# A change to a kernel

A Trainium2 kernel in Tile. Each change is traced through the code before it is run; then its result is given, and at the end why.

## The inputs

From the reference program:

~~~python
D_MODEL = 1024
BATCH = 1
SEQ = 512
DEPTH = 2
N_MIXERS = 2
N_LAYERS_A = (DEPTH + 1) // 2
N_LAYERS_B = DEPTH // 2
A_HEADS = 4
A_QK_DIM = D_MODEL // (2 * A_HEADS)
A_V_DIM = D_MODEL // A_HEADS
A_CHUNK = 128
A_HQ = A_HEADS * A_QK_DIM
A_HV = A_HEADS * A_V_DIM
A_IN_COLS = 2 * A_HQ + 2 * A_HV + 2 * A_HEADS
B_HEADS = 8
B_HEAD_DIM = D_MODEL // (2 * B_HEADS)
B_V_DIM = 2 * B_HEAD_DIM
B_ROT_DIM = B_HEAD_DIM // 4
ROPE_THETA = 500000.0
Q_BLOCK = 128
B_IN_COLS = 3 * D_MODEL
N_EXPERTS = 16
N_GROUPS = 4
EXPERTS_PER_GROUP = N_EXPERTS // N_GROUPS
TOP_K = 2
D_EXPERT = 512
MOE_BLOCK = 128
EPS = 1e-6
kernel_name = "hybrid_mlstm_diffattn_grouped_moe"
_drawn_inputs = setup_inputs
def setup_inputs(seed: int = 0) -> dict:
    key = jax.random.key(seed)
    ks = jax.random.split(key, 24)
    f32 = jnp.float32
    nrm = lambda k, shape, s: jax.random.normal(k, shape, f32) * s
    offs = jax.random.randint(ks[2], (BATCH, 1), 0, 4096, dtype=jnp.int32)
    positions = offs + jnp.arange(SEQ, dtype=jnp.int32)[None, :]
    f_bias = jnp.linspace(3.0, 6.0, A_HEADS, dtype=f32)[None, :] + nrm(ks[8], (N_LAYERS_A, A_HEADS), 0.1)
    i_bias = nrm(ks[9], (N_LAYERS_A, A_HEADS), 0.1)
    return {
        "x": nrm(ks[0], (BATCH, SEQ, D_MODEL), 1.0),
        "c": nrm(ks[1], (BATCH, D_MODEL), 1.0),
        "positions": positions,
        "norm1": 1.0 + nrm(ks[3], (DEPTH, D_MODEL), 0.02),
        "norm2": 1.0 + nrm(ks[4], (DEPTH, D_MODEL), 0.02),
        "w_ada": nrm(ks[5], (DEPTH, D_MODEL, 6 * D_MODEL), 0.5 * D_MODEL ** -0.5),
        "b_ada": nrm(ks[6], (DEPTH, 6 * D_MODEL), 0.02),
        "a_w_in": nrm(ks[7], (N_LAYERS_A, D_MODEL, A_IN_COLS), D_MODEL ** -0.5),
        "a_b_if": jnp.concatenate([i_bias, f_bias], axis=-1),
        "a_h_norm": 1.0 + nrm(ks[10], (N_LAYERS_A, A_HV), 0.02),
        "a_w_out": nrm(ks[11], (N_LAYERS_A, A_HV, D_MODEL), A_HV ** -0.5),
        "b_w_in": nrm(ks[12], (N_LAYERS_B, D_MODEL, B_IN_COLS), D_MODEL ** -0.5),
        "b_q_norm": 1.0 + nrm(ks[13], (N_LAYERS_B, B_HEAD_DIM), 0.02),
        "b_k_norm": 1.0 + nrm(ks[14], (N_LAYERS_B, B_HEAD_DIM), 0.02),
        "b_lam_q1": nrm(ks[15], (N_LAYERS_B, B_HEAD_DIM), 0.1),
        "b_lam_k1": nrm(ks[16], (N_LAYERS_B, B_HEAD_DIM), 0.1),
        "b_lam_q2": nrm(ks[17], (N_LAYERS_B, B_HEAD_DIM), 0.1),
        "b_lam_k2": nrm(ks[18], (N_LAYERS_B, B_HEAD_DIM), 0.1),
        "b_o_norm": 1.0 + nrm(ks[19], (N_LAYERS_B, B_V_DIM), 0.02),
        "b_w_out": nrm(ks[20], (N_LAYERS_B, D_MODEL, D_MODEL), D_MODEL ** -0.5),
        "w_router": nrm(ks[21], (D_MODEL, N_EXPERTS), D_MODEL ** -0.5),
        "router_bias": nrm(ks[22], (N_EXPERTS,), 0.01),
        "moe_w_gu": nrm(ks[23], (DEPTH, N_EXPERTS, D_MODEL, 2 * D_EXPERT), D_MODEL ** -0.5),
        "moe_w_down": nrm(jax.random.fold_in(key, 99), (DEPTH, N_EXPERTS, D_EXPERT, D_MODEL), D_EXPERT ** -0.5),
    }
def setup_inputs(seed=0):
    import zlib
    import numpy as np
    out = dict(_drawn_inputs(seed))
    spreads = {}
    factors = {'norm1': 2.78,
     'a_h_norm': 3.254,
     'b_q_norm': 8.0,
     'b_k_norm': 8.0,
     'b_lam_q1': 2.977,
     'b_lam_k1': 3.399,
     'b_lam_q2': 3.238,
     'b_lam_k2': 4.015,
     'b_o_norm': 5.079}
    for name, (base, spread) in spreads.items():
        noise = np.random.default_rng([zlib.crc32(name.encode()), seed]).standard_normal(out[name].shape)
        drawn = base * np.exp(spread * noise) if base else spread * noise
        out[name] = __import__('jax').numpy.asarray(drawn.astype(out[name].dtype))
    for name, factor in factors.items():
        out[name] = (out[name] * factor).astype(out[name].dtype)
    return out
~~~

## The kernel

This version passes the check below. Parts that the changes do not touch are left out, as marked.

~~~python
import math
from contextlib import ExitStack
from itertools import chain
import numpy as np
import concourse.bass as bass
import concourse.tile as tile
from concourse import mybir
from concourse.bass import ds
from concourse._compat import with_exitstack
F32 = mybir.dt.float32
F32R = mybir.dt.float32r
BF16 = mybir.dt.bfloat16
I32 = mybir.dt.int32
AF = mybir.ActivationFunctionType
ALU = mybir.AluOpType
AX = mybir.AxisListType
PSUM = bass.MemoryType.PSUM
DRAM = bass.MemoryType.DRAM
P = 128
S = 512
D = 1024
NT = S // P
NK = D // P
EPS = 1e-6
NEG = -1e30
AH = 4
ADV = 256
AQK = 512
BH = 8
BHD = 64
ROPE_HALF = 8
ROPE_THETA = 500000.0
NE = 16
EPG = 4
DE = 512
OOB = 1 << 20
N_RAW = 3
N_RAW2 = 7
N_RAW3 = 3
MAGIC = 12582912.0
# ... lines 41 to 44 left out
def trunk(ctx, tc, x, c, positions, norm1, norm2, w_ada, b_ada, a_w_in, a_b_if, a_h_norm, a_w_out,
# ... lines 46 to 48 left out
    V, A, T, G, SP = nc.vector, nc.scalar, nc.tensor, nc.gpsimd, nc.sync
    const = ctx.enter_context(tc.tile_pool(name="const", bufs=1))
    raws = ctx.enter_context(tc.tile_pool(name="raws", bufs=N_RAW))
    wsp = ctx.enter_context(tc.tile_pool(name="wsp", bufs=3))
    small = ctx.enter_context(tc.tile_pool(name="small", bufs=2))
    dram = ctx.enter_context(tc.tile_pool(name="dram", bufs=1, space=DRAM))
    ps_mm = ctx.enter_context(tc.tile_pool(name="ps_mm", bufs=4, space=PSUM))
    ps_y = ctx.enter_context(tc.tile_pool(name="ps_y", bufs=2, space=PSUM))
    ps_t = ctx.enter_context(tc.tile_pool(name="ps_t", bufs=2, space=PSUM))
    def mm_tile(name):
        return ps_mm.tile([P, 512], F32, tag="mm", name=name)
    def y_tile(name):
        return ps_y.tile([P, 512], F32, tag="y", name=name)
    def t_tile(name):
        return ps_t.tile([P, 512], F32, tag="t", name=name)
    queue = []
    clock = [0, 0]
    def later(delay, fn):
        clock[1] += 1
        queue.append((clock[0] + delay * 1.5, clock[1], fn))
    def run_first():
        first = min(queue, key=lambda q: q[:2])
        queue.remove(first)
        first[2]()
    def step(most=2):
        clock[0] += 1
        for _ in range(most):
            if queue and min(q[0] for q in queue) <= clock[0]:
                run_first()
    def drain():
        while queue:
            clock[0] = max(clock[0], min(q[0] for q in queue))
            run_first()
    live = {}
    def take(what, most):
        while live.get(what, 0) >= most:
            run_first()
        live[what] = live.get(what, 0) + 1
    def give(what):
        live[what] -= 1
    xt = []
    for t in range(NT):
        x_t = const.tile([P, D], F32, name=f"x{t}")
        SP.dma_start(x_t, x[0, t * P:(t + 1) * P, :])
        xt.append(x_t)
    jp = const.tile([P, P], F32, name="jp")
    G.iota(jp, pattern=[[1, P]], base=0, channel_multiplier=-1, allow_small_or_imprecise_dtypes=True)
    ident = const.tile([P, P], F32, name="ident")
    V.tensor_scalar(ident, jp, 0.0, None, op0=ALU.is_equal)
    before = const.tile([P, P], BF16, name="before")
    V.tensor_scalar(before, jp, 0.0, None, op0=ALU.is_gt)
    maskT = const.tile([P, P], F32, name="maskT")
    V.tensor_scalar(maskT, jp, 0.0, NEG, op0=ALU.is_lt, op1=ALU.mult)
    maskW = const.tile([P, S], F32, name="maskW")
    V.memset(maskW[:, 0:S - P], 0.0)
    V.tensor_scalar(maskW[:, S - P:], jp, 0.0, NEG, op0=ALU.is_gt, op1=ALU.mult)
    ones_b = const.tile([P, P], BF16, name="ones_b")
    V.memset(ones_b, 1.0)
    ones_f = const.tile([P, P], F32, name="ones_f")
    V.memset(ones_f, 1.0)
    nhalf = const.tile([P, 16], F32, name="nhalf")
    V.memset(nhalf, -0.5)
    upto_f = const.tile([P, P], F32, name="upto_f")
    V.tensor_scalar(upto_f, jp, 0.0, None, op0=ALU.is_ge)
    with tc.tile_pool(name="start", bufs=1) as start:
        vrow = start.tile([P, P], F32, name="vrow")
# ... lines 115 to 117 left out
        vrow2 = start.tile([16, P], F32, name="vrow2")
        A.dma_start(vrow2, norm2.rearrange("l (r p) -> (l r) p", p=P))
        pv = t_tile("pv")
        T.transpose(pv[:, 0:120], vrow[0:120, :], ident[0:120, 0:120])
        T.transpose(pv[:, 128:144], vrow2, ident[0:16, 0:16])
    vcol = const.tile([P, 144], F32, name="vcol")
# ... lines 124 to 128 left out
    cact = const.tile([P, NK], F32, name="cact")
    A.activation(cact, vcol[:, 96:104], AF.Silu)
    wrt = const.tile([P, NK, NE], F32, name="wrt")
    rbias = const.tile([P, NE], F32, name="rbias")
    eidx = const.tile([P, 2, NE], F32, name="eidx")
    left = const.tile([P, EPG, EPG], F32, name="left")
    jidx = const.tile([1, 8, NE], F32, name="jidx")
    val = const.tile([P, NT, 2, 2], I32, name="val")
    marks = const.tile([P, NT, 2, 3], F32, name="marks")
    slot = const.tile([P, P], F32, name="slot")
    lists, h2ds, yds = [], [], []
    for l in range(2):
        lists.append(dram.tile([S * NE, 2], I32, name=f"list{l}"))
        h2ds.append(dram.tile([S, D], F32, name=f"h2d{l}"))
        yds.append(dram.tile([2 * S, D], F32, name=f"yd{l}"))
    def moe_constants():
        fill = room[0].tile([P, P], I32, name="fill")
        G.memset(fill, OOB)
        G.dma_start(wrt, w_router.rearrange("(k p) e -> p k e", p=P))
        G.dma_start(rbias, router_bias.rearrange("(o e) -> o e", o=1).to_broadcast([P, NE]))
        G.iota(eidx, pattern=[[0, 2], [1, NE]], base=0, channel_multiplier=0, allow_small_or_imprecise_dtypes=True)
        G.iota(left, pattern=[[1, EPG], [-1, EPG]], base=0, channel_multiplier=0, allow_small_or_imprecise_dtypes=True)
        V.tensor_scalar(left, left, 0.0, None, op0=ALU.is_gt)
        G.iota(jidx, pattern=[[1, 8], [0, NE]], base=0, channel_multiplier=0, allow_small_or_imprecise_dtypes=True)
        G.iota(val[:, :, :, 0], pattern=[[2 * P, NT], [1, 2]], base=0, channel_multiplier=2)
        G.iota(val[:, :, :, 1], pattern=[[P, NT], [0, 2]], base=0, channel_multiplier=1)
        small_ints = dict(allow_small_or_imprecise_dtypes=True)
        G.iota(marks[:, :, :, 0], pattern=[[1, NT], [0, 2]], base=1, channel_multiplier=0, **small_ints)
        G.iota(marks[:, :, :, 1], pattern=[[0, NT], [1, 2]], base=0, channel_multiplier=2, **small_ints)
        G.iota(marks[:, :, :, 2], pattern=[[0, NT], [0, 2]], base=0, channel_multiplier=1, **small_ints)
        G.iota(slot, pattern=[[1, P]], base=0, channel_multiplier=0, **small_ints)
        for l in range(2):
            G.dma_start(lists[l].rearrange("(p f) two -> p (f two)", p=P), fill)
    def load(src, a, n, name, where=None):
        pool, tag, bufs = where or (raws, "raw", N_RAW)
        raw = pool.tile([P, a, n], F32, tag=tag, name=name, bufs=bufs)
        SP.dma_start(raw, src)
        return raw
    def split(raw, a, n, name):
        hi = wsp.tile([P, a, n], F32R, tag="whi", name=name + "h")
        lo = wsp.tile([P, a, n], F32R, tag="wlo", name=name + "l")
        A.activation(hi, raw, AF.Copy)
        V.tensor_tensor(lo, raw, hi.bitcast(F32), op=ALU.subtract)
        return hi, lo
    def triple(p0, p1, xh, xl, hi, lo, first, last):
        hi, lo = hi.rearrange("p o n -> p (o n)"), lo.rearrange("p o n -> p (o n)")
        T.matmul(p0, xh, hi[:, 0:512], start=first, stop=False)
        T.matmul(p1, xh, hi[:, 512:], start=first, stop=False)
        T.matmul(p0, xh, lo[:, 0:512], start=False, stop=False)
        T.matmul(p1, xh, lo[:, 512:], start=False, stop=False)
        T.matmul(p0, xl, hi[:, 0:512], start=False, stop=last)
        T.matmul(p1, xl, hi[:, 512:], start=False, stop=last)
    wk = lambda w: w.rearrange("(k p) n -> p k n", p=P)
    room = [None, 2, []]
    mod = const.tile([P, 2, 6, NK], F32, name="mod")
    def ada(l, j):
        if room[2]:
            room[2].pop()()
        acc = room[0].tile([P, D], F32, tag="acc", name=f"acc{l}{j}", bufs=room[1])
        for ch in range(4):
# ... lines 189 to 200 left out
    def ada_sums(l, j, acc):
        ps = t_tile(f"psada{l}{j}")
        for k in range(NK):
            T.matmul(ps[:, k:k + 1], acc[:, k * P:(k + 1) * P], ones_f[:, 0:1], start=True, stop=True)
        V.tensor_tensor(mod[:, l, j], ps[:, 0:NK], badc[:, l, j], op=ALU.add)
    def ada_half(l, hf, where):
        accs = []
        for i, j in enumerate((1, 0)):
            acc = room[0].tile([P, D], F32, tag="acc", name=f"acc{l}{j}{hf}", bufs=2)
# ... lines 210 to 221 left out
        def sums():
            ps = t_tile(f"psada{l}{hf}")
            for i in range(2):
                for k in range(4):
                    T.matmul(ps[:, (1 - i) * 4 + k:(1 - i) * 4 + k + 1], accs[i][:, k * P:(k + 1) * P],
                             ones_f[:, 0:1], start=True, stop=True)
            c4 = slice(hf * 4, hf * 4 + 4)
            V.tensor_tensor(mod[:, l, 0:2, c4], ps[:, 0:8].rearrange("p (j k) -> p j k", j=2), badc[:, l, 0:2, c4],
                            op=ALU.add)
        return sums
    def modulation_parts(l):
        for i, j in (((0, 2), (0, 3), (0, 4), (0, 5), (1, 0), (1, 1)), ((1, 2), (1, 3), (1, 4), (1, 5)))[l]:
            yield from ada(i, j)
    def modscale(l, j, nrm, name):
        a = small.tile([P, NK], F32, tag="modscale", name=name, bufs=4)
        V.tensor_scalar(a, mod[:, l, j], 1.0, None, op0=ALU.add)
        V.tensor_tensor(a, a, nrm, op=ALU.mult)
        return a
    def rowbcast(dst, col):
        for hf in range(2):
            ps = t_tile("psrow")
            for k in range(4):
                T.transpose(ps[:, k * P:(k + 1) * P], col[:, hf * 4 + k:hf * 4 + k + 1].to_broadcast([P, P]), ident)
            A.activation(dst[:, hf * 512:(hf + 1) * 512], ps, AF.Copy)
    def rstd_of(src, ncol, count, name):
        r = small.tile([P, ncol], F32, tag=f"rstd{ncol}", name=name, bufs=4)
        V.tensor_scalar(r, src, 1.0 / count, EPS, op0=ALU.mult, op1=ALU.add)
        G.tensor_tensor(r, r, nhalf[:, 0:ncol], op=ALU.pow)
        return r
    def normed(t, xn, name, on=V):
        ss = small.tile([P, 1], F32, tag="ss", name="ss" + name, bufs=4)
        A.activation(xn, xt[t], AF.Square, accum_out=ss)
        r = rstd_of(ss, 1, D, "r" + name)
        if on is A:
            A.activation(xn, xt[t], AF.Copy, scale=r)
        else:
            on.tensor_scalar(xn, xt[t], r, None, op0=ALU.mult)
        return xn
    def normed_T(l, pool):
        xn4 = pool.tile([P, NT, D + 4], F32, tag="xn", name=f"xn4{l}")
        xT = pool.tile([P, NK, S], F32, tag="xnT", name=f"xnT{l}")
# ... lines 263 to 275 left out
    def modulated(l, xT, hhi, hlo, kts=range(NK)):
        k0, k1 = kts[0], kts[-1] + 1
        a1 = small.tile([P, NK], F32, tag="modscale", name=f"a1_{l}{k0}", bufs=4)
        V.tensor_scalar(a1[:, k0:k1], mod[:, l, 1, k0:k1], 1.0, None, op0=ALU.add)
        V.tensor_tensor(a1[:, k0:k1], a1[:, k0:k1], n1c[:, l, k0:k1], op=ALU.mult)
        sh = mod[:, l, 0]
        for kt in kts:
            V.tensor_scalar(xT[:, kt], xT[:, kt], a1[:, kt:kt + 1], sh[:, kt:kt + 1], op0=ALU.mult, op1=ALU.add)
            A.activation(hhi[:, kt], xT[:, kt], AF.Copy)
            V.tensor_tensor(hlo[:, kt], xT[:, kt], hhi[:, kt].bitcast(F32), op=ALU.subtract)
    def rows_to_T(row, t, dhi, dlo, name):
        for hf in range(2):
            ps = t_tile(f"{name}{hf}")
            for k in range(4):
                kt = hf * 4 + k
                T.transpose(ps[:, k * P:(k + 1) * P], row[:, kt * P:(kt + 1) * P], ident)
            pv3 = ps.rearrange("p (k t) -> p k t", k=4)
            dh = dhi[:, hf * 4:hf * 4 + 4, t * P:(t + 1) * P]
            A.activation(dh, pv3, AF.Copy)
            V.tensor_tensor(dlo[:, hf * 4:hf * 4 + 4, t * P:(t + 1) * P], pv3, dh.bitcast(F32), op=ALU.subtract)
    def strip(w, col0, name, mix, n=512):
        a = 1024 // n
        for k0 in range(0, NK, 2 * a):
            raw = load(wk(w[k0 * P:(k0 + 2 * a) * P, col0:col0 + n]), 2 * a, n, f"{name}w{k0}")
            for k in (0, a):
                yield k0 + k, split(raw[:, k:k + a], a, n, f"{name}s{k0 + k}")
                next(mix, None)
    def proj_rows(hhi, hlo, w, col0, evac, name, mix, n=512):
        ps = [mm_tile(f"{name}p{t}")[:, 0:n] for t in range(NT)]
        for kt0, (hi, lo) in strip(w, col0, name, mix, n):
# ... lines 306 to 317 left out
        ps = [mm_tile(f"{name}p{h}") for h in range(4)]
        for kt0, (hi, lo) in strip(w, col0, name, mix):
# ... lines 320 to 329 left out
    def residual(t, n0, ps, grow):
        tmp = small.tile([P, 512], F32, tag="restmp", name="restmp", bufs=1)
        V.tensor_tensor(tmp, ps, grow[:, n0:n0 + 512], op=ALU.mult)
        V.tensor_tensor(xt[t][:, n0:n0 + 512], xt[t][:, n0:n0 + 512], tmp, op=ALU.add)
    def out_proj(l, half, grow, hi, lo, w_out, mods, done):
        ts = (2 * half, 2 * half + 1)
        ps = {(t, n): mm_tile(f"po{l}{t}{n}") for t in ts for n in range(2)}
        parts = {}
        def products(t, kt):
            triple(ps[t, 0], ps[t, 1], hi[:, kt, t * P:(t + 1) * P], lo[:, kt, t * P:(t + 1) * P],
                   *parts[kt], kt == 0, kt == NK - 1)
            if kt == NK - 1:
                for n in range(2):
                    residual(t, n * 512, ps[t, n], grow)
                done(t)
            step()
        for ch in range(4):
# ... lines 347 to 358 left out
    def mlstm(outer, mods):
        w_in = a_w_in[0]
        hhi = outer.tile([P, NK, S], F32R, tag="hhi", name="hhi")
        hlo = outer.tile([P, NK, S], F32R, tag="hlo", name="hlo")
        with ExitStack() as st:
            pool = st.enter_context(tc.tile_pool(name="mls", bufs=1))
# ... lines 365 to 368 left out
            def second_half():
                sums = ada_half(0, 1, ((pool, "h8", 2), (pool, "h8", 2), None, None))
                yield
                sums()
                modulated(0, xT, hhi, hlo, range(4, 8))
                yield
            wg_raw = pool.tile([P, NK, 2 * AH], F32, name="wg_raw")
            G.dma_start(wg_raw, wk(w_in[:, 3072:3080]))
            bif = pool.tile([P, 2 * AH], F32, name="bif")
            G.dma_start(bif, a_b_if[0:1, :].to_broadcast([P, 2 * AH]))
            hn = pool.tile([P, D], F32, name="hn")
            G.dma_start(hn, a_h_norm[0:1, :].to_broadcast([P, D]))
            later(12, moe_constants)
            gt = lambda name: pool.tile([P, NT, AH], F32, name=name)
            NCH = NT * AH
            av, wv, ie, dec, enm, nm, b, bl = (gt(n) for n in ("av", "wv", "ie", "dec", "enm", "nm", "b", "bl"))
            as4 = lambda ps, o: ps[:, o:o + NCH].rearrange("p (t h) -> p t h", t=NT)
            def gates_split():
                wg = pool.tile([P, NK, 4 * AH], F32R, name="wg")
                G.tensor_copy(wg[:, :, 0:8], wg_raw)
                G.tensor_tensor(wg[:, :, 8:16], wg_raw, wg[:, :, 0:8].bitcast(F32), op=ALU.subtract)
                later(8, lambda: gates_logits(wg))
            def gates_logits(wg):
                psg = t_tile("psg")
                for kt in range(NK):
                    T.matmul(psg[0:16], wg[:, kt], hhi[:, kt], start=kt == 0, stop=False)
                    T.matmul(psg[0:16], wg[:, kt], hlo[:, kt], start=False, stop=kt == NK - 1)
                gT = pool.tile([16, S], F32, name="gT")
                A.activation(gT, psg[0:16], AF.Copy)
                later(2, lambda: gates_turn(gT))
            def gates_turn(gT):
# ... lines 400 to 403 left out
                ga = pool.tile([P, NT, 2 * AH], F32, name="ga")
# ... lines 405 to 418 left out
            def gates_sums(ig, lf):
                psb = t_tile("psb")
                lf2 = lf.rearrange("p t h -> p (t h)")
                T.matmul(psb[:, 0:NCH], upto_f, lf2, start=True, stop=True)
                T.matmul(psb[:, NCH:2 * NCH], ones_f, lf2, start=True, stop=True)
                V.tensor_copy(b, as4(psb, 0))
                V.tensor_copy(bl, as4(psb, NCH))
                V.tensor_tensor(av, ig, b, op=ALU.subtract)
                later(3, gates_rows)
            def gates_rows():
                psa = t_tile("psa")
                T.transpose(psa[0:NCH, 0:P], av.rearrange("p t h -> p (t h)"), ident)
                ar = pool.tile([NCH, P], F32, name="ar")
                cm = pool.tile([NCH, P], F32, name="cm")
                V.tensor_copy(ar, psa[0:NCH, 0:P])
                V.tensor_tensor_scan(cm, ar, ar, NEG, op0=ALU.max, op1=ALU.max)
                later(3, lambda: gates_cols(cm))
            def gates_cols(cm):
# ... lines 437 to 440 left out
                mp = pool.tile([P, NT + 1, AH], F32, name="mp")
# ... lines 442 to 457 left out
            qT = pool.tile([P, AH, S], F32, tag="qT", name="qT")
            kT = pool.tile([P, AH, S], F32, tag="kT", name="kT")
# ... lines 460 to 465 left out
            va = pool.tile([P, NT, AH, ADV + 1], F32, tag="xn", name="va")
            V.memset(va[:, :, :, ADV:ADV + 1], 1.0)
            hrows = [pool.tile([P, 2, D], F32, tag="h8", name=f"hrow{q}", bufs=2) for q in range(2)]
            hrow = lambda t: hrows[t // 2][:, t % 2]
            core = pool.tile([P, NK, S], F32, tag="xnT", name="core").rearrange("p k s -> p (k s)")
            W = 2 * (ADV + 1)
# ... lines 472 to 476 left out
            def prep(g, i):
# ... lines 478 to 483 left out
                dT = pool.tile([P, 2, P], F32, tag="dT", name=f"dT{g}{i}", bufs=2)
                V.tensor_tensor(dT, ps[:, 0:2 * P].rearrange("p (h t) -> p h t", h=2),
                                maskT[:, None, :].to_broadcast([P, 2, P]), op=ALU.add)
                if i:
                    qis[g, i] = pool.tile([P, 2, P], F32, tag="qi", name=f"qi{g}{i}", bufs=2)
# ... lines 489 to 495 left out
                sTs[g, i] = pool.tile([P, 2, P], F32, tag="sT", name=f"sT{g}{i}", bufs=3)
                V.tensor_tensor(sTs[g, i], py[:, 0:2 * P].rearrange("p (h t) -> p h t", h=2), dT, op=ALU.mult)
            def kprep(g, i):
                take("kws", 2)
                kw[g, i] = kws[len(kw) % 2]
                ps = t_tile(f"k{g}{i}")
                for n in range(2):
                    T.transpose(ps[:, n * P:(n + 1) * P], kT[:, 2 * g + n, cs[i]], ident)
                for n in range(2):
                    V.tensor_scalar(kw[g, i][:, n], ps[:, n * P:(n + 1) * P], wv[:, i, 2 * g + n:2 * g + n + 1], None,
                                    op0=ALU.mult)
            def numer(g, i):
# ... lines 508 to 515 left out
                r = pool.tile([P, 2], F32, tag="r2", name=f"r2{g}{i}", bufs=2)
# ... lines 517 to 520 left out
                ss = pool.tile([P, 2], F32, tag="ss2", name=f"ss2{g}{i}", bufs=2)
                for n in range(2):
                    junk = pool.tile([P, ADV], BF16, tag="jk", name=f"jk{i}{n}", bufs=1)
# ... lines 524 to 528 left out
                gate(g, i)
            def gate(g, i):
                ready[g, i] = ready.get((g, i), 0) + 1
                if ready[g, i] == 2:
                    hr = hrow(i)[:, g * 512:(g + 1) * 512].rearrange("p (h d) -> p h d", h=2)
                    V.tensor_tensor(hr, hr, nums[i][:, :, 0:ADV], op=ALU.mult)
            def update(g, i):
                give("kws")
                for n in range(2):
                    h = 2 * g + n
                    pn = y_tile(f"c{i}{h}")
                    T.matmul(pn[:, 0:ADV + 1], kw[g, i][:, n], va[:, i, h], start=True, stop=True)
                    if i == 0:
                        V.tensor_copy(cst[:, h], pn[:, 0:ADV + 1])
                    else:
                        V.scalar_tensor_tensor(cst[:, h], cst[:, h], dec[:, i, h:h + 1], pn[:, 0:ADV + 1],
                                               op0=ALU.mult, op1=ALU.add)
            def pair(g):
                for i in range(NT):
                    later(1 + 4 * i, lambda i=i: prep(g, i))
                    later(5 + 4 * i, lambda i=i: numer(g, i))
                    if i < NT - 1:
                        later(2 + 4 * i, lambda i=i: kprep(g, i))
                        later(6 + 4 * i, lambda i=i: update(g, i))
            def evac_v(t, ps, s):
                A.activation(va[:, t, 2 * s:2 * s + 2, 0:ADV], ps.rearrange("p (h d) -> p h d", h=2), AF.Copy)
            def evac_o(t, ps, s):
                hr = hrow(t)[:, s * 512:(s + 1) * 512]
                A.activation(hr, ps, AF.Sigmoid)
                V.tensor_tensor(hr, hr, hn[:, s * 512:(s + 1) * 512], op=ALU.mult)
                gate(s, t)
# ... lines 560 to 569 left out
            h2hi = outer.tile([P, NK, S], F32R, tag="hhi", name="h2hi")
            h2lo = outer.tile([P, NK, S], F32R, tag="hlo", name="h2lo")
# ... lines 572 to 578 left out
    def rope_tables(pool):
        pos_i = pool.tile([P, NT], I32, name="pos_i")
        G.dma_start(pos_i, positions[0, :].rearrange("(t p) -> p t", p=P))
        pos = pool.tile([P, NT], F32, name="pos")
        V.tensor_copy(pos, pos_i)
        freq = pool.tile([P, ROPE_HALF], F32, name="freq")
# ... lines 585 to 587 left out
        ang, n, r, q = (pool.tile(shape, F32, name=nm) for nm in ("ang", "nturn", "rem", "quad"))
# ... lines 589 to 601 left out
    def attention(outer, mods):
# ... lines 603 to 605 left out
        hhi = outer.tile([P, NK, S], F32R, tag="hhi", name="hhi1")
        hlo = outer.tile([P, NK, S], F32R, tag="hlo", name="hlo1")
        with ExitStack() as st:
            pool = st.enter_context(tc.tile_pool(name="att", bufs=1))
# ... lines 610 to 612 left out
            lamv = pool.tile([P, 4, BHD], F32, name="lamv")
            for i, v in enumerate((b_lam_q1, b_lam_k1, b_lam_q2, b_lam_k2)):
                G.dma_start(lamv[:, i], v[0:1, :].to_broadcast([P, BHD]))
            lam2 = pool.tile([P, 2], F32, name="lam2")
            nlam = pool.tile([P, 1], F32, name="nlam")
# ... lines 618 to 623 left out
            onr = pool.tile([P, 1], F32, name="onr")
# ... lines 625 to 627 left out
            for nm, w in (("q", b_q_norm), ("k", b_k_norm)):
                wr = pool.tile([P, R2], F32, name=f"wr{nm}")
                G.dma_start(wr, w[0:1, 0:R2].to_broadcast([P, R2]))
                wc = pool.tile([P, 1], F32, name=f"wc{nm}")
# ... lines 632 to 634 left out
                tab = pool.tile([P, NT, 2 * R2], F32, name=f"tab{nm}")
# ... lines 636 to 643 left out
            qT = pool.tile([P, BH, S], F32, tag="xnT", name="qTb")
            kT = pool.tile([P, BH, S], F32, name="kTb")
            v = pool.tile([P, NT, D + 4], F32, tag="xn", name="vb")
            orow = [pool.tile([P, BH, P], F32, name=f"orow{j}") for j in range(NT)]
            oss = pool.tile([P, NT, BH], F32, name="oss")
            pending = [BH] * NT
            def evac_qk(t, ps, dst, tab, wc, h0, nh):
                ng, n = 2 * nh, nh * P
                take("qrow", 4)
                row = pool.tile([P, 512], F32, tag="qrow", name="qrow", bufs=4)[:, 0:n]
                sq = pool.tile([P, 512], F32, tag="p1", name="qsq", bufs=3)[:, 0:n]
                ss = pool.tile([P, 8], F32, tag="qss", name="qss", bufs=3)[:, 0:ng]
# ... lines 656 to 661 left out
                rot = pool.tile([P, 8, R2], F32, tag="rot", name="rot", bufs=2)[:, 0:ng]
# ... lines 663 to 667 left out
                def turn():
                    give("qrow")
                    pt = t_tile("qkT")[:, 0:n]
                    for h in range(nh):
                        T.transpose(pt[:, h * P:(h + 1) * P], row[:, h * P:(h + 1) * P], ident)
                    A.activation(dst[:, h0:h0 + nh, t * P:(t + 1) * P], pt.rearrange("p (h t) -> p h t", h=nh),
                                 AF.Copy, scale=wc)
                later(6, turn)
            def scores(j, h):
# ... lines 677 to 680 left out
                mx = pool.tile([P, 6], F32, tag="mx", name=f"mx{j}{h}", bufs=4)
                for cc in range(2):
# ... lines 683 to 686 left out
                    p = pool.tile([P, S], F32, tag=f"p{cc}", name=f"p{j}{h}{cc}", bufs=3)
# ... lines 688 to 699 left out
            def probs_T(j, h, p0, mx):
                take("aT", 2)
                give("p0")
                n = (j + 1) * P
                pt = t_tile(f"aT{j}{h}")
                for kb in range(j + 1):
                    T.transpose(pt[:, kb * P:(kb + 1) * P], p0[:, kb * P:(kb + 1) * P], ident)
                aT = pool.tile([P, S], F32, tag="aT", name=f"aTs{j}{h}", bufs=2)
                A.activation(aT[:, 0:n], pt[:, 0:n], AF.Copy)
                later(2, lambda: values(j, h, aT, mx))
            def values(j, h, aT, mx):
# ... lines 711 to 717 left out
                junk = pool.tile([P, P], BF16, tag="ojk", name="ojk")
# ... lines 719 to 722 left out
            def heads(js, hs, gap):
                for n, (j, h) in enumerate((j, h) for j in js for h in hs):
                    later(1 + gap * n, lambda j=j, h=h: scores(j, h))
# ... lines 726 to 734 left out
            ohi = outer.tile([P, NK, S], F32R, tag="hhi", name="ohi")
            olo = outer.tile([P, NK, S], F32R, tag="hlo", name="olo")
            def heads_to_T(j):
                r = rstd_of(oss[:, j], BH, P, f"ors{j}")
                V.tensor_tensor(orow[j], orow[j], r[:, :, None].to_broadcast([P, BH, P]), op=ALU.mult)
                later(3, lambda: heads_turn(j))
            def heads_turn(j):
                for hf in range(2):
# ... lines 743 to 747 left out
                    o32 = pool.tile([P, S], F32, tag="aT", name="o32", bufs=2)
# ... lines 749 to 759 left out
    def ranks(pool, dst, v, n):
        shape = [P, n, EPG, EPG]
        other, own = v[:, :, None, :].to_broadcast(shape), v[:, :, :, None].to_broadcast(shape)
        gt, eq = (pool.tile(shape, F32, tag=f"{nm}{n}", name=nm, bufs=1) for nm in ("gt", "eq"))
        V.tensor_tensor(eq, other, own, op=ALU.is_equal)
        V.tensor_tensor(gt, other, own, op=ALU.is_gt)
        V.tensor_tensor(eq, eq, left[:, None].to_broadcast(shape), op=ALU.mult)
        V.tensor_tensor(gt, gt, eq, op=ALU.add)
        V.tensor_reduce(dst, gt, axis=AX.X, op=ALU.add)
    def route(l, ahead, pool, h2d, lst_d):
        arow, srow = (pool.tile([P, D], F32, name=n) for n in ("arow", "srow"))
        rowbcast(arow, modscale(l, 4, n2c[:, l], f"a2_{l}"))
        rowbcast(srow, mod[:, l, 3])
        gw = ahead.tile([P, 2, NT], F32, name="gw")
        lst = ahead.tile([P, NE, 2], I32, name="lst")
        count = ahead.tile([1, NE], F32, name="count")
        eid = ahead.tile([P, 2, NT], F32, name="eid")
        pk = ahead.tile([P, 2, NT], F32, name="pk")
        ohb = pool.tile([P, NT, NE], BF16, name="ohb")
        xgs = [ahead.tile([P, D], F32, name=f"xg{i}") for i in range(2)]
        psr, psl = {}, []
        g4 = lambda v: v.rearrange("p t (g e) -> p (t g) e", e=EPG)
        def tile_done(t):
            h2 = pool.tile([P, D], F32, name=f"h2{t}") if t < 2 else xgs[t - 2]
            normed(t, h2, f"e{l}{t}", A)
            on = G if t < 2 else V
            on.tensor_tensor(h2, h2, arow, op=ALU.mult)
            on.tensor_tensor(h2, h2, srow, op=ALU.add)
            later(2, lambda: turn(t, h2))
        def turn(t, h2):
            h2T = pool.tile([P, NK, P], F32, tag="h2T", name=f"h2T{t}", bufs=2)
# ... lines 791 to 801 left out
        def logits(t, h2T):
            if t % 2 == 0:
                psr[t // 2] = y_tile(f"psr{t}")
            o = psr[t // 2][:, (t % 2) * NE:(t % 2 + 1) * NE]
            for kt in range(NK):
                T.matmul(o, h2T[:, kt], wrt[:, kt], start=kt == 0, stop=kt == NK - 1)
            if t % 2:
                choose(t // 2)
        def choose(q):
            r3 = lambda n: pool.tile([P, 2, NE], F32, tag=n, name=n, bufs=2)
# ... lines 812 to 816 left out
            gs = pool.tile([P, 2, 4], F32, tag="gs", name="gs", bufs=2)
            grk = pool.tile([P, 2, 4], F32, tag="grk", name="grk", bufs=2)
# ... lines 819 to 826 left out
        def place(q, sc, ohs, tmp):
# ... lines 828 to 840 left out
            for k, oh in enumerate(ohs):
                told = pool.tile([P, 2, 3, NE], BF16, tag="told", name="told", bufs=2)
# ... lines 843 to 846 left out
                for n in range(2):
                    hot = pool.tile([P, P], BF16, tag="hot", name="hot", bufs=4)
# ... lines 849 to 854 left out
            rt = pool.tile([P, 2], F32, tag="rt", name="rt", bufs=2)
# ... lines 856 to 865 left out
        def fill_list(ps):
            ls = pool.tile([P, 3, NE], F32, name="ls")
            le = pool.tile([P, NE], F32, name="le")
            lf = pool.tile([P, NE, 2], F32, name="lf")
            V.tensor_copy(ls, ps[:, 0:3 * NE].rearrange("p (c e) -> p c e", c=3))
            V.tensor_scalar(le, ls[:, 0], 0.0, float(OOB), op0=ALU.is_equal, op1=ALU.mult)
            for i, n in enumerate((2 * P, P)):
                V.scalar_tensor_tensor(lf[:, :, i], ls[:, 0], float(n), ls[:, 1 + i], op0=ALU.mult, op1=ALU.add)
                V.scalar_tensor_tensor(lf[:, :, i], lf[:, :, i], float(-n), le, op0=ALU.add, op1=ALU.add)
            V.tensor_copy(lst, lf)
        def fill_lists():
            dst_f = ahead.tile([P, 2, NT], F32, name="dst_f")
            dst = ahead.tile([P, 2, NT], I32, name="dst")
            V.scalar_tensor_tensor(dst_f, pk, float(NE), eid, op0=ALU.mult, op1=ALU.add)
            V.tensor_copy(dst, dst_f)
            scat = []
            for t in range(NT):
                for k in range(2):
                    si = G.indirect_dma_start(
                        out=lst_d[:, :], out_offset=bass.IndirectOffsetOnAxis(ap=dst[:, k, t:t + 1], axis=0),
                        in_=val[:, t, k], in_offset=None)
                    for o in scat:
                        tc.declare_no_dep(si.ins, o.ins, reason="each assignment has a slot of its own")
                    scat.append(si)
        return tile_done, xgs, gw, lst, count, fill_lists
    def overflow_blocks(pool, count):
        nb = pool.tile([1, NE], F32, name="nb")
        cum = pool.tile([1, NE], F32, name="cum")
        gt = pool.tile([1, NE], F32, name="gt")
        V.tensor_scalar(nb, count, float(P), None, op0=ALU.is_gt)
        for q in (2, 3):
            V.tensor_scalar(gt, count, float(q * P), None, op0=ALU.is_gt)
            V.tensor_tensor(nb, nb, gt, op=ALU.add)
        V.tensor_tensor_scan(cum, ones_f[0:1, 0:NE], nb, 0.0, op0=ALU.mult, op1=ALU.add)
        le = pool.tile([1, 8, NE], F32, name="le")
        V.tensor_tensor(le, cum[:, None, :].to_broadcast([1, 8, NE]), jidx, op=ALU.is_le)
        eb = pool.tile([1, 2, 8], F32, name="eb")
        V.tensor_reduce(eb[:, 0], le, axis=AX.X, op=ALU.add)
        V.tensor_tensor(le, le, nb[:, None, :].to_broadcast([1, 8, NE]), op=ALU.mult)
        V.tensor_reduce(eb[:, 1], le, axis=AX.X, op=ALU.add)
        V.scalar_tensor_tensor(eb[:, 1], eb[:, 1], -1.0, jidx[:, :, 0], op0=ALU.mult, op1=ALU.add)
        V.tensor_scalar(eb[:, 1], eb[:, 1], 1.0, None, op0=ALU.add)
        ebi = pool.tile([1, 17], I32, name="ebi")
        V.tensor_copy(ebi[:, 0:16], eb.rearrange("p a b -> p (a b)"))
        V.tensor_copy(ebi[:, 16:17], cum[:, NE - 1:NE])
        return ebi
    def moe(l, pool, ahead, far, grow, xgs, gw, lst, count, fill_lists):
        h2d, yd, lst_d = h2ds[l], yds[l], lists[l]
        turn = [0]
        def where():
            i = turn[0] % (N_RAW + N_RAW2 + N_RAW3)
            turn[0] += 1
            return None if i in (1, 4, 7) else (far, "raw3", N_RAW3) if i >= N_RAW + N_RAW2 else (ahead, "raw2", N_RAW2)
        def gather_T(itok, xg, nm):
            G.indirect_dma_start(out=xg, out_offset=None, in_=h2d[:, :],
                                 in_offset=bass.IndirectOffsetOnAxis(ap=itok, axis=0),
                                 bounds_check=S - 1, oob_is_err=False)
            xhi = pool.tile([P, NK, P], F32R, tag="xhi", name="xhi" + nm, bufs=2)
            xlo = pool.tile([P, NK, P], F32R, tag="xlo", name="xlo" + nm, bufs=2)
            rows_to_T(xg, 0, xhi, xlo, "xT" + nm)
            return xhi, xlo, mm_tile("pg" + nm), mm_tile("pu" + nm)
        def gate_up(state, gu, chunks, nm):
            xhi, xlo, pg, pu = state
            for ch in chunks:
                raw = load(gu(ch), 2, D, f"gu{nm}{ch}", where())
                for k in range(2):
                    kt = ch * 2 + k
                    hi, lo = split(raw[:, k:k + 1], 1, D, f"gus{nm}{kt}")
                    triple(pg, pu, xhi[:, kt], xlo[:, kt], hi, lo, kt == 0, kt == NK - 1)
        def activate(state, nm):
            _, _, pg, pu = state
            act = pool.tile([P, DE], F32, tag="act", name="act" + nm, bufs=2)
            A.activation(act, pg, AF.Silu)
            V.tensor_tensor(act, act, pu, op=ALU.mult)
            return act
        def act_T(act, nm):
            ahi = pool.tile([P, 4, P], F32R, tag="ahi", name="ahi" + nm, bufs=2)
            alo = pool.tile([P, 4, P], F32R, tag="alo", name="alo" + nm, bufs=2)
            ps = t_tile("aT" + nm)
            for k in range(4):
                T.transpose(ps[:, k * P:(k + 1) * P], act[:, k * P:(k + 1) * P], ident)
            pv3 = ps.rearrange("p (k t) -> p k t", k=4)
            A.activation(ahi, pv3, AF.Copy)
            V.tensor_tensor(alo, pv3, ahi.bitcast(F32), op=ALU.subtract)
            return ahi, alo
        def project_down(ahi, alo, down, irow, nm):
            py = [y_tile("py0" + nm), y_tile("py1" + nm)]
            for ch in range(2):
                raw = load(down(ch), 2, D, f"dn{nm}{ch}", where())
                for k in range(2):
                    kt = ch * 2 + k
                    hi, lo = split(raw[:, k:k + 1], 1, D, f"dns{nm}{kt}")
                    triple(py[0], py[1], ahi[:, kt], alo[:, kt], hi, lo, kt == 0, kt == 3)
            yo = pool.tile([P, D], F32, tag="yo", name="yo" + nm, bufs=2)
            for n in range(2):
                A.activation(yo[:, n * 512:(n + 1) * 512], py[n], AF.Copy)
            G.tensor_tensor(yo, yo, grow, op=ALU.mult)
            return G.indirect_dma_start(out=yd[:, :], out_offset=bass.IndirectOffsetOnAxis(ap=irow, axis=0),
                                        in_=yo, in_offset=None, bounds_check=2 * S - 1, oob_is_err=False)
        def gu_of(e):
            return lambda ch: wk(moe_w_gu[l, e, ch * 256:(ch + 1) * 256, :])
        def down_of(e):
            return lambda ch: wk(moe_w_down[l, e, ch * 256:(ch + 1) * 256, :])
        scat = []
        cur = gather_T(lst[:, 0, 1:2], xgs[0], "e0")
        gate_up(cur, gu_of(0), (0, 1), "e0")
        for e in range(NE):
            nxt = gather_T(lst[:, e + 1, 1:2], xgs[(e + 1) % 2], f"e{e + 1}") if e + 1 < NE else None
            gate_up(cur, gu_of(e), (2, 3), f"e{e}")
            act = activate(cur, f"e{e}")
            if nxt:
                gate_up(nxt, gu_of(e + 1), (0,), f"e{e + 1}")
            aT = act_T(act, f"e{e}")
            if nxt:
                gate_up(nxt, gu_of(e + 1), (1,), f"e{e + 1}")
            si = project_down(*aT, down_of(e), lst[:, e, 0:1], f"e{e}")
            for o in scat:
                tc.declare_no_dep(si.ins, o.ins, reason="each assignment has a row of its own")
            scat.append(si)
            cur = nxt
            if e == 0:
                fill_lists()
                ebi = overflow_blocks(pool, count)
        nblk = nc.values_load(ebi[0:1, 16:17], min_val=0, max_val=7)
        lov = pool.tile([P, 2], I32, name="lov")
        blk = lst_d.rearrange("(b s e) two -> b s e two", b=NT, e=NE)
        with tc.For_i(0, nblk, 1) as j:
            er = SP.value_load(ebi[0:1, ds(j, 1)], min_val=0, max_val=NE - 1)
            br = SP.value_load(ebi[0:1, ds(j + 8, 1)], min_val=1, max_val=NT - 1)
            SP.dma_start(lov, blk[ds(br, 1), :, ds(er, 1), :].rearrange("b s e two -> (b s e) two"))
            cur = gather_T(lov[:, 1:2], xgs[0], "o")
            gate_up(cur, lambda ch: wk(moe_w_gu[l, ds(er, 1), ch * 256:(ch + 1) * 256, :].rearrange(
                "o k n -> (o k) n")), (0, 1, 2, 3), "o")
            project_down(*act_T(activate(cur, "o"), "o"),
                         lambda ch: wk(moe_w_down[l, ds(er, 1), ch * 256:(ch + 1) * 256, :].rearrange(
                             "o k n -> (o k) n")), lov[:, 0:1], "o")
        for t in range(NT):
            yk = raws.tile([P, 2, D], F32, tag="raw", name=f"yk{t}")
            SP.dma_start(yk, yd[t * 2 * P:(t + 1) * 2 * P, :].rearrange("(p k) d -> p k d", k=2))
            for k in range(2):
                A.activation(yk[:, k], yk[:, k], AF.Copy, scale=gw[:, k, t:t + 1])
                V.tensor_tensor(xt[t], xt[t], yk[:, k], op=ALU.add)
            if l == 1:
                SP.dma_start(out[0, t * P:(t + 1) * P, :], xt[t])
    def dump():
        for t in range(NT):
            SP.dma_start(out[0, t * P:(t + 1) * P, :], xt[t])
    def layer(l, w_out, st):
        with tc.tile_pool(name=f"outer{l}", bufs=1, side="right") as outer:
            grow = lambda: outer.tile([P, D], F32, tag="grow", name=f"grow{l}")
            mods = modulation_parts(l)
            mixer = (mlstm, attention)[l](outer, mods)
            hi, lo = next(mixer)
            g1 = grow()
            rowbcast(g1, mod[:, l, 2])
            todo = []
            out_proj(l, 0, g1, hi, lo, w_out, mods, todo.append)
            for _ in chain(mods, mixer):
                pass
            while room[2]:
                room[2].pop()()
            ahead = st.enter_context(tc.tile_pool(name=f"ahead{l}", bufs=1))
            gm = ahead.tile([P, D], F32, name="growm")
            rowbcast(gm, mod[:, l, 5])
            with tc.tile_pool(name=f"rt{l}", bufs=1, side="right") as pool:
# ... lines 1031 to 1035 left out
        if upto > 2 * l + 1:
            pool = st.enter_context(tc.tile_pool(name=f"moe{l}", bufs=1))
            far = st.enter_context(tc.tile_pool(name=f"far{l}", bufs=1, side="right"))
# ... lines 1039 to 1046 left out
_INS = ['x', 'c', 'positions', 'norm1', 'norm2', 'w_ada', 'b_ada', 'a_w_in', 'a_b_if', 'a_h_norm', 'a_w_out',
        'b_w_in', 'b_q_norm', 'b_k_norm', 'b_lam_q1', 'b_lam_k1', 'b_lam_q2', 'b_lam_k2', 'b_o_norm', 'b_w_out',
        'w_router', 'router_bias', 'moe_w_gu', 'moe_w_down']
_OUTS = [((1, 512, 1024), 'float32')]
def kernel(**inputs):
# ... lines 1052 to 1055 left out
    for name in _INS:
        a = np.ascontiguousarray(inputs[name])
        arrays[f"in_{name}_dram"] = a
        args.append(nc.dram_tensor(f"in_{name}_dram", a.shape, mybir.dt.from_np(a.dtype), kind="ExternalInput").ap())
    for i, (shape, dtype) in enumerate(_OUTS):
        dt = mybir.dt.from_np(np.dtype(dtype))
        args.append(nc.dram_tensor(f"out_{i}_dram", shape, dt, kind="ExternalOutput").ap())
# ... lines 1063 to 1068 left out
~~~

## The check

Each version is built for the chip and then run in the instruction-level simulator with its race detector on. The run must end, and the outputs must be finite and agree with the reference within bounds. A version can fail by a data race, a semaphore race, a deadlock, NaN or inf, wrong values, a read of memory that it has not written, or a refusal by the build. The simulator fills memory that was never written with NaN and refuses most reads of bytes that still belong to an earlier tile. Tile gives a tile its slot at its first write; tiles of one tag take their slots in the order in which the code first writes them, while other ready work may be reordered; a deadlock over slots is found when the kernel is built.

## Change 1, to the kernel above

~~~diff
--- before.py
+++ after.py
@@ -136,11 +136,12 @@
     val = const.tile([P, NT, 2, 2], I32, name="val")
     marks = const.tile([P, NT, 2, 3], F32, name="marks")
     slot = const.tile([P, P], F32, name="slot")
-    lists, h2ds, yds = [], [], []
+    lists, h2ds, yds, gwds = [], [], [], []
     for l in range(2):
         lists.append(dram.tile([S * NE, 2], I32, name=f"list{l}"))
         h2ds.append(dram.tile([S, D], F32, name=f"h2d{l}"))
         yds.append(dram.tile([2 * S, D], F32, name=f"yd{l}"))
+        gwds.append(dram.tile([2 * S, 1], F32, name=f"gwd{l}"))
     def moe_constants():
         fill = room[0].tile([P, P], I32, name="fill")
         G.memset(fill, OOB)
@@ -910,7 +911,7 @@
         V.tensor_copy(ebi[:, 16:17], cum[:, NE - 1:NE])
         return ebi
     def moe(l, pool, ahead, far, grow, xgs, gw, lst, count, fill_lists):
-        h2d, yd, lst_d = h2ds[l], yds[l], lists[l]
+        h2d, yd, gwd, lst_d = h2ds[l], yds[l], gwds[l], lists[l]
         turn = [0]
         def where():
             i = turn[0] % (N_RAW + N_RAW2 + N_RAW3)
@@ -948,7 +949,7 @@
             A.activation(ahi, pv3, AF.Copy)
             V.tensor_tensor(alo, pv3, ahi.bitcast(F32), op=ALU.subtract)
             return ahi, alo
-        def project_down(ahi, alo, down, irow, nm):
+        def project_down(ahi, alo, down, nm):
             py = [y_tile("py0" + nm), y_tile("py1" + nm)]
             for ch in range(2):
                 raw = load(down(ch), 2, D, f"dn{nm}{ch}", where())
@@ -956,17 +957,72 @@
                     kt = ch * 2 + k
                     hi, lo = split(raw[:, k:k + 1], 1, D, f"dns{nm}{kt}")
                     triple(py[0], py[1], ahi[:, kt], alo[:, kt], hi, lo, kt == 0, kt == 3)
-            yo = pool.tile([P, D], F32, tag="yo", name="yo" + nm, bufs=2)
+            return py
+        def yo_tile(nm):
+            return pool.tile([P, D], F32, tag="yo", name="yo" + nm, bufs=2)
+        def scatter(yo, irow):
+            si = G.indirect_dma_start(out=yd[:, :], out_offset=bass.IndirectOffsetOnAxis(ap=irow, axis=0),
+                                      in_=yo, in_offset=None, bounds_check=2 * S - 1, oob_is_err=False)
+            for o in scattered:
+                tc.declare_no_dep(si.ins, o.ins, reason="each assignment has a row of its own")
+            return si
+        def prepare(rows, nm):
+            zero = yo_tile("z" + nm)
+            G.memset(zero, 0.0)
+            si = scatter(zero, rows[:, 0:1])
+            gate = pool.tile([P, 1], F32, tag="gate", name="gate" + nm, bufs=2)
+            G.memset(gate, 0.0)
+            G.indirect_dma_start(out=gate, out_offset=None, in_=gwd[:, :],
+                                 in_offset=bass.IndirectOffsetOnAxis(ap=rows[:, 0:1], axis=0),
+                                 bounds_check=2 * S - 1, oob_is_err=False)
+            tok = pool.tile([P, 1], F32, tag="tok", name="tok" + nm, bufs=2)
+            V.tensor_copy(tok, rows[:, 1:2])
+            sel = pool.tile([P, NT, P], F32R, tag="sel", name="sel" + nm, bufs=1)
+            for t in range(NT):
+                V.tensor_scalar(sel[:, t], slot, float(t * P), tok, op0=ALU.add, op1=ALU.is_equal)
+            return si, gate, sel
+        def add_to_tokens(py, gate, sel, nm):
+            yo = yo_tile(nm)
             for n in range(2):
-                A.activation(yo[:, n * 512:(n + 1) * 512], py[n], AF.Copy)
-            G.tensor_tensor(yo, yo, grow, op=ALU.mult)
-            return G.indirect_dma_start(out=yd[:, :], out_offset=bass.IndirectOffsetOnAxis(ap=irow, axis=0),
-                                        in_=yo, in_offset=None, bounds_check=2 * S - 1, oob_is_err=False)
+                V.scalar_tensor_tensor(yo[:, n * 512:(n + 1) * 512], py[n], gate, grow[:, n * 512:(n + 1) * 512],
+                                       op0=ALU.mult, op1=ALU.mult)
+            hi, lo = split(yo[:, None, :], 1, D, "yos" + nm)
+            for t in range(NT):
+                for n in range(2):
+                    cols = slice(n * 512, (n + 1) * 512)
+                    ps = mm_tile(f"pc{nm}{t}{n}")
+                    T.matmul(ps, sel[:, t], hi[:, 0, cols], start=True, stop=False)
+                    T.matmul(ps, sel[:, t], lo[:, 0, cols], start=False, stop=True)
+                    V.tensor_tensor(xt[t][:, cols], xt[t][:, cols], ps, op=ALU.add)
         def gu_of(e):
             return lambda ch: wk(moe_w_gu[l, e, ch * 256:(ch + 1) * 256, :])
         def down_of(e):
             return lambda ch: wk(moe_w_down[l, e, ch * 256:(ch + 1) * 256, :])
-        scat = []
+        def overflow():
+            ebi = overflow_blocks(pool, count)
+            nblk = nc.values_load(ebi[0:1, 16:17], min_val=0, max_val=7)
+            lov = pool.tile([P, 2], I32, name="lov")
+            blk = lst_d.rearrange("(b s e) two -> b s e two", b=NT, e=NE)
+            with tc.For_i(0, nblk, 1) as j:
+                er = SP.value_load(ebi[0:1, ds(j, 1)], min_val=0, max_val=NE - 1)
+                br = SP.value_load(ebi[0:1, ds(j + 8, 1)], min_val=1, max_val=NT - 1)
+                SP.dma_start(lov, blk[ds(br, 1), :, ds(er, 1), :].rearrange("b s e two -> (b s e) two"))
+                _, gate, sel = prepare(lov, "o")
+                cur = gather_T(lov[:, 1:2], xgs[0], "o")
+                gate_up(cur, lambda ch: wk(moe_w_gu[l, ds(er, 1), ch * 256:(ch + 1) * 256, :].rearrange(
+                    "o k n -> (o k) n")), (0, 1, 2, 3), "o")
+                py = project_down(*act_T(activate(cur, "o"), "o"),
+                                  lambda ch: wk(moe_w_down[l, ds(er, 1), ch * 256:(ch + 1) * 256, :].rearrange(
+                                      "o k n -> (o k) n")), "o")
+                add_to_tokens(py, gate, sel, "o")
+        def combine():
+            for t in range(NT):
+                yk = raws.tile([P, 2, D], F32, tag="raw", name=f"yk{t}")
+                SP.dma_start(yk, yd[t * 2 * P:(t + 1) * 2 * P, :].rearrange("(p k) d -> p k d", k=2))
+                for k in range(2):
+                    A.activation(yk[:, k], yk[:, k], AF.Copy, scale=gw[:, k, t:t + 1])
+                    V.tensor_tensor(xt[t], xt[t], yk[:, k], op=ALU.add)
+        scattered = []
         cur = gather_T(lst[:, 0, 1:2], xgs[0], "e0")
         gate_up(cur, gu_of(0), (0, 1), "e0")
         for e in range(NE):
@@ -978,34 +1034,27 @@
             aT = act_T(act, f"e{e}")
             if nxt:
                 gate_up(nxt, gu_of(e + 1), (1,), f"e{e + 1}")
-            si = project_down(*aT, down_of(e), lst[:, e, 0:1], f"e{e}")
-            for o in scat:
-                tc.declare_no_dep(si.ins, o.ins, reason="each assignment has a row of its own")
-            scat.append(si)
+            py = project_down(*aT, down_of(e), f"e{e}")
+            if nxt:
+                yo = yo_tile(f"e{e}")
+                for n in range(2):
+                    A.activation(yo[:, n * 512:(n + 1) * 512], py[n], AF.Copy)
+                G.tensor_tensor(yo, yo, grow, op=ALU.mult)
+                scattered.append(scatter(yo, lst[:, e, 0:1]))
+            else:
+                add_to_tokens(py, gate, sel, f"e{e}")
             cur = nxt
             if e == 0:
+                G.dma_start(gwd.rearrange("(t p k) o -> p k (t o)", t=NT, k=2), gw)
                 fill_lists()
-                ebi = overflow_blocks(pool, count)
-        nblk = nc.values_load(ebi[0:1, 16:17], min_val=0, max_val=7)
-        lov = pool.tile([P, 2], I32, name="lov")
-        blk = lst_d.rearrange("(b s e) two -> b s e two", b=NT, e=NE)
-        with tc.For_i(0, nblk, 1) as j:
-            er = SP.value_load(ebi[0:1, ds(j, 1)], min_val=0, max_val=NE - 1)
-            br = SP.value_load(ebi[0:1, ds(j + 8, 1)], min_val=1, max_val=NT - 1)
-            SP.dma_start(lov, blk[ds(br, 1), :, ds(er, 1), :].rearrange("b s e two -> (b s e) two"))
-            cur = gather_T(lov[:, 1:2], xgs[0], "o")
-            gate_up(cur, lambda ch: wk(moe_w_gu[l, ds(er, 1), ch * 256:(ch + 1) * 256, :].rearrange(
-                "o k n -> (o k) n")), (0, 1, 2, 3), "o")
-            project_down(*act_T(activate(cur, "o"), "o"),
-                         lambda ch: wk(moe_w_down[l, ds(er, 1), ch * 256:(ch + 1) * 256, :].rearrange(
-                             "o k n -> (o k) n")), lov[:, 0:1], "o")
-        for t in range(NT):
-            yk = raws.tile([P, 2, D], F32, tag="raw", name=f"yk{t}")
-            SP.dma_start(yk, yd[t * 2 * P:(t + 1) * 2 * P, :].rearrange("(p k) d -> p k d", k=2))
-            for k in range(2):
-                A.activation(yk[:, k], yk[:, k], AF.Copy, scale=gw[:, k, t:t + 1])
-                V.tensor_tensor(xt[t], xt[t], yk[:, k], op=ALU.add)
-            if l == 1:
+            if e == 1:
+                overflow()
+                si, gate, sel = prepare(lst[:, NE - 1], f"e{NE - 1}")
+                scattered.append(si)
+            if e == NE - 2:
+                combine()
+        if l == 1:
+            for t in range(NT):
                 SP.dma_start(out[0, t * P:(t + 1) * P, :], xt[t])
     def dump():
         for t in range(NT):
~~~

### Trace

**Step 1, the diff in order.**
- `gwds`: a DRAM tile [1024, 1] F32 for each layer.
- `moe` binds `gwd`. `project_down` loses `irow` and returns `py` (tag `y`).
- New helpers: `yo_tile`, `scatter` (writes `yd`), `prepare` (zero tile, tags `gate` x2, `tok` x2, `sel` x1) and `add_to_tokens` (tags `yo`, `whi`/`wlo`, `mm`, then `xt`).
- `overflow` moves to e = 1, and `combine` to e = 14. Expert 15 goes through `add_to_tokens`.
- `gwd` is written at e = 0. The output stores follow the expert loop.

**Step 2, the gate table.** `val[...,0]` has pattern `[[2*P, NT],[1, 2]]` with multiplier 2, so a row id is 256t + 2p + k. The view `"(t p k) o -> p k (t o)"` puts (p,k,t) at 256t + 2p + k, with shape [128,2,4], and `gw` is [P,2,NT]. For t=3, p=127, k=1 this gives 768+254+1 = 1023, the last row. Is merging `(t o)` legal when t has step 256? The size of o is 1. The existing `(b s e)` view likewise merges a strided s with a one-wide e. The source is SBUF, the queue is SWDGE, there is no cast, and there are 1024 four-byte runs. Its first reader comes at e = 1, through the tracked tile.

**Step 3, padding.** Does an unused slot deliver anything? In `fill_list`, an empty slot gets OOB−256 and OOB−128. Both exceed the bounds 1023 and 511, so the DMAs skip them. `G.memset(gate, 0.0)` covers all 128 gates before the gather. `tok` is about 10^6, so no `sel` entry matches. `xg` in skipped rows keeps older finite rows: `xgs` were written as h2 tiles 2 and 3. The product is finite times 0. Overflow rows use the same fill value OOB. No NaN and no stray token arises here.

**Step 4, the selection product.** `sel[p,t,m]` is (m + 128t == tok[p]). For token 130, only t=1, m=2 is set. The matmul gives sum over p of sel[p,m]·y[p,n], the token's row. K=128, M=128, N=512, so one bank is filled. `sel`, `hi` and `lo` are all F32R, and `sel` holds exact 0/1. hi start, lo stop: one group per bank. The value is gate·grow·py, equal to the former `gw` scaling. `V.scalar_tensor_tensor` has one PSUM tensor `py[n]`, an SBUF pointer scalar and SBUF `grow`; the Trainium skill's PSUM page allows one PSUM tensor input to VectorE. `V.tensor_tensor(xt, xt, ps)` also has one.

**Step 5, coverage of `yd`.** Does `combine` at e = 14 read unwritten rows? Experts 0 to 14 have scattered their first 128 slots. Expert 15's first slots were zeroed by `prepare(lst[:, NE - 1], ...)` at e = 1. Every overflow block, expert 15's included, is zeroed inside the loop. All 1024 assignments are therefore named once. Zeroed rows contribute 0, and their values reach `xt` through the selection product. No real scatter follows onto a zeroed row. Closed.

**Step 6, order of the scatters.** `declare_no_dep` removes only scatter-to-scatter edges, and the rows are disjoint. The loop's own scatter is not in `scattered`, so later ones keep an edge to it. The source `yo` slots are still tracked for reuse. `combine` reads `yd` through its tile; no declaration removes a read edge. Whether the builder retains all fifteen writers after such declarations is not printed. `fill_lists` followed by the `blk` read has the same shape. This stays a residual doubt and not a finding.

**Step 7, PSUM slots around the moved loop.** At e = 1 the open tiles are pg/pu of e2, after chunks 0 and 1. Those of e1 were read by `activate`, so two of four `mm` slots are free. In the loop, pg/pu "o" take both and are released by `activate`. Then `pc` (t,n) = (0,0),(0,1) take both, and (1,0) reuses the first after its V add. The last, (3,1), does likewise. Could (1,0) be made to take e2's slot, which is freed only after the loop? Tile allocates from the free pool, so a held slot is not demanded. `py` "o" uses two `y` slots, which e1's two Copies have released. e2's partial sums lie in other banks, so the loop's `first_mm` does not clear their bits. After the loop, chunks (2,3) continue them with start false.

**Step 8, SBUF slots.** `xhi`/`xlo`: e2 holds one of two and "o" takes the other. `xgs[0]` held e2's rows, which were transposed before the loop; the tracked overwrite is harmless, and e3 uses `xgs[1]`. `sel` has one buffer: the loop's last use is its 8 selection groups, and `prepare` for e15 comes after the loop and holds it until the end. There is no later `sel`. `gate` needs at most two. `yo` has two: "zo" leaves when its scatter ends. `whi`/`wlo`: `yos` holds one pair, with no other split waiting on it. No cycle is seen.

**Step 9, space.** Bytes per partition:
- const 24512 as printed; raws 24576; wsp 24576; small about 2700.
- ahead 12640 plus raw2 57344; far 24576.
- moe pool before: 36864 plus about 900.

That is about 208700. New: sel 2048 + gate 64 + tok 64 = 2176, giving about 210900. The limit is about 208 KiB, so roughly 2 KiB remain. Lines 124 to 128, 1031 to 1035 and 1039 to 1046 are left out; `vcol`'s 144 columns appear to supply the bias and norm views. It fits on the printed sum.

**Step 10, moved reads.** `count` comes from `route`. `lst_d` is filled by `moe_constants` and by the scatters of `fill_lists` at e = 0, before `overflow` at e = 1. `slot` is written by iota in `moe_constants`. `gate, sel` are bound at e = 1 and used only when `nxt` is None, at e = 15; the loop's own names are local to `overflow`. `cur` inside `overflow` is local too, so e2's state survives. `xt` adds from the loop, `combine` and e15 all run on V in tracked order, and the stores for l = 1 follow them.

**Step 11, weighing.** No fault follows from the printed lines. The riskiest access is the earlier read of `yd` in `combine`; it is closed by the zero scatters in `prepare` and the tile's read edges. Second is slot pressure in `mm`, closed by free-pool allocation, and third the tight space. The forecast is that the check will be passed, with a data race on `yd` or a space refusal as the likeliest alternatives.

Verdict before the run: it passes the check (chance of passing: 72 in 100).

### Result

The version deadlocked.

~~~text
DeadlockException: Deadlock detected!
Tile dne40_3726 (needed by I-3727, InstDMACopy from kernel.py::166) is waiting for a slot of tag 'raw3' of pool 'far0' (bufs=3); all of that tag's slots are held by dne20_3378, dne21_3400, gue31_3354.
Tile pgo_3051 (needed by I-2984, BassTileLoopBlock from kernel.py::1006) is waiting for a slot of tag 'mm' of pool 'ps_mm' (bufs=4); only 2 of that tag's slots are held (by pge2_2794, pue2_2795), but this control-flow block can't start until as many are free as its body uses.
If the tiles on a line above must be live at the same time, raise bufs= for their tag or give some of them another tag.
  line 1112, in kernel: with tile.TileContext(nc, schedule_with_timeline_sim=True) as tc:
~~~

## Trying a fix

Step 7 found two of four `mm` slots free and closed the matter too early. The second message line says `pge2_2794` and `pue2_2795` hold two slots, while the loop block starts only when as many are free as its body uses. The body writes `pgo`, `puo` and eight `pc` tiles on `mm`, so it reserves more than two. `gate_up(cur, gu_of(e), (2, 3), ...)` for e = 2 follows the loop, so e2's pair cannot be released first. The first line is a result: `gue31`, `dne20` and `dne21`, loaded ahead, fill `raw3` while their users wait behind the loop. A repair must bring the body's `mm` need down to two. Moving `pc` to tag `y` does this: by then `py` has been read into `yo`, and no `y` tile is open across the loop. More `mm` slots would need banks, and all eight are in use.

~~~diff
--- before.py
+++ after.py
@@ -991,5 +991,5 @@
                 for n in range(2):
                     cols = slice(n * 512, (n + 1) * 512)
-                    ps = mm_tile(f"pc{nm}{t}{n}")
+                    ps = y_tile(f"pc{nm}{t}{n}")
                     T.matmul(ps, sel[:, t], hi[:, 0, cols], start=True, stop=False)
                     T.matmul(ps, sel[:, t], lo[:, 0, cols], start=False, stop=True)
~~~

The body now uses two `mm` slots, exactly what e2 leaves free, and two `y` slots, both free once e1's copies end. Elsewhere it can claim all of `t`, `yo` and `whi`/`wlo`, none of which stays held across the loop on the printed lines; `xhi`/`xlo` need one of two, `sel` its only one. The patch adds no space. The earlier read of `yd` remains the risk that the deadlock may have hidden. Chance of passing: 70 in 100.

The patched version passed the check.

The run confirms that taking `pc` off `mm` ends the deadlock, and that the total space and the earlier read of `yd` pass this check; the patched version was not run on a chip. It cures the fault and keeps the whole change. Expert 15's `pc` tiles also move to the two `y` slots shared with `py`. The try says that a repair must bring the body's `mm` need down to two; that is too strict. Writing e2's first chunks only after the loop would leave all four `mm` slots free for the body, at the price of the work done ahead. Tag `t` might also serve the loop's `pc`.

## Why change 1 failed

The deciding rule is the one in the message: a control-flow block starts only when as many slots of a tag are free as its whole body uses, however its tiles might recycle them one after another. Before the change the loop followed all sixteen experts. No accumulator was open across it, and its body wrote only two tiles of that tag.

On a chip. The build stops while the instructions are being ordered, so no program exists and nothing reaches a chip.

The trace in hindsight. Step 7 went wrong. It found the right place, and even asked whether a `pc` tile could need e2's slot. It closed that with "Tile allocates from the free pool, so a held slot is not demanded", counting slots as if the body's tiles were taken one at a time in straight-line code.

What a control-flow block must have free before it starts was never checked. Setting the ten `mm` tiles that the body writes, on four slots, against the two slots held across `with tc.For_i(0, nblk, 1) as j:` would have raised the doubt, given the block rule. Step 11's "closed by free-pool allocation" rests on the same assumption. Step 8 left out the raw tags; the first message line shows `raw3` full of loads whose users wait behind the loop. Step 6's "fifteen writers" leaves out the zero scatter for expert 15; with it `scattered` holds sixteen by the time of `combine`, and the loop's scatters write `yd` too. That count did not decide the run.

Step 6's doubt about `combine` reading `yd` is not a fault that the check found: the patched version keeps those lines and passes.

To carry over. When a Tile loop or another control-flow block is placed between the first write and the last use of tiles in SBUF or PSUM, subtract the slots held across it by tiles that the body does not use from each tag's bufs and compare the rest with the slots, at most bufs, that the whole body uses. Tiles that the body could recycle one after another in straight-line code may still have to be free before the block starts.
